# A change to a kernel

A Trainium2 kernel in raw Bass. Each change is traced through the code before it is run; then its result is given, and at the end why.

## The inputs

From the reference program:

~~~python
D_MODEL = 1024
BATCH = 1
SEQ = 512
DEPTH = 1
HEAD_DIM = 64
N_HEADS_SB = 8
N_HEADS_FOX = 8
D_SB = N_HEADS_SB * HEAD_DIM
D_FOX = N_HEADS_FOX * HEAD_DIM
D_MIX = D_SB + D_FOX
D_IN = 3 * D_SB + 3 * D_FOX + N_HEADS_FOX
D_FF = 2816
D_PLE = 256
BLOCK_Q = 128
EPS = 1e-6
FFN_RES_WEIGHT = 0.5
FORGET_BIAS_INIT = 3.0
kernel_name = "hybrid_stickbreak_fox_macaron_block"
_drawn_inputs = setup_inputs
def setup_inputs(seed: int = 0) -> dict:
    key = jax.random.key(seed)
    ks = iter(jax.random.split(key, 32))
    def dense(shape, fan_in):
        return jax.random.normal(next(ks), (DEPTH,) + shape, jnp.float32) * (fan_in ** -0.5)
    def gain(dim):
        return 1.0 + 0.02 * jax.random.normal(next(ks), (DEPTH, dim), jnp.float32)
    inp = {}
    inp["x"] = jax.random.normal(next(ks), (BATCH, SEQ, D_MODEL), jnp.float32)
    inp["p"] = jax.random.normal(next(ks), (DEPTH, BATCH, SEQ, D_PLE), jnp.float32)
    inp["ffn1_pre_g"] = gain(D_MODEL)
    inp["ffn1_w_gate"] = dense((D_MODEL, D_FF), D_MODEL)
    inp["ffn1_w_up"] = dense((D_MODEL, D_FF), D_MODEL)
    inp["ffn1_w_down"] = dense((D_FF, D_MODEL), D_FF)
    inp["ffn1_post_g"] = gain(D_MODEL)
    inp["mix_pre_g"] = gain(D_MODEL)
    inp["w_in"] = dense((D_MODEL, D_IN), D_MODEL)
    inp["b_forget"] = FORGET_BIAS_INIT + 0.5 * jax.random.normal(next(ks), (DEPTH, N_HEADS_FOX), jnp.float32)
    inp["sb_group_g"] = gain(D_SB)
    inp["fox_group_g"] = gain(D_FOX)
    inp["w_out"] = dense((D_MIX, D_MODEL), D_MIX)
    inp["mix_post_g"] = gain(D_MODEL)
    inp["ffn2_pre_g"] = gain(D_MODEL)
    inp["ffn2_w_gate"] = dense((D_MODEL, D_FF), D_MODEL)
    inp["ffn2_w_up"] = dense((D_MODEL, D_FF), D_MODEL)
    inp["ffn2_w_down"] = dense((D_FF, D_MODEL), D_FF)
    inp["ffn2_post_g"] = gain(D_MODEL)
    inp["ple_pre_g"] = gain(D_MODEL)
    inp["w_ple_gate"] = dense((D_MODEL, D_MODEL), D_MODEL)
    inp["w_ple_proj"] = dense((D_PLE, D_MODEL), D_PLE)
    inp["ple_post_g"] = gain(D_MODEL)
    return inp
def setup_inputs(seed=0):
    import zlib
    import numpy as np
    out = dict(_drawn_inputs(seed))
    spreads = {}
    factors = {'ffn1_pre_g': 3.938,
     'ffn1_post_g': 5.565,
     'mix_pre_g': 3.333,
     'sb_group_g': 23.919,
     'fox_group_g': 24.442,
     'mix_post_g': 12.32,
     'ffn2_pre_g': 24.019,
     'ffn2_post_g': 37.685,
     'ple_pre_g': 33.9,
     'ple_post_g': 24.111}
    for name, (base, spread) in spreads.items():
        noise = np.random.default_rng([zlib.crc32(name.encode()), seed]).standard_normal(out[name].shape)
        drawn = base * np.exp(spread * noise) if base else spread * noise
        out[name] = __import__('jax').numpy.asarray(drawn.astype(out[name].dtype))
    for name, factor in factors.items():
        out[name] = (out[name] * factor).astype(out[name].dtype)
    return out
~~~

## The kernel

This version passes the check below. Parts that the changes do not touch are left out, as marked.

~~~python
import concourse.bass as bass
from concourse import mybir
from contextlib import ExitStack
P = 128
SEQ = 512
D = 1024
DC = D // P
FF = 2816
FC = FF // P
HEADS = 8
HD = 64
TILES = HEADS // 2
D_PLE = 256
TB = SEQ // P
EPS = 1e-6
MASKED = -1e30
GAINS = [("ffn1_pre_g", 8), ("ffn1_post_g", 8), ("mix_pre_g", 8), ("sb_group_g", 4), ("fox_group_g", 4),
         ("mix_post_g", 8), ("ffn2_pre_g", 8), ("ffn2_post_g", 8), ("ple_pre_g", 8), ("ple_post_g", 8)]
GAIN_AT = {}
GAIN_ROWS = 0
for _name, _rows in GAINS:
    GAIN_AT[_name] = GAIN_ROWS
    GAIN_ROWS += _rows
SLOTS = 4
STEP_UNITS = 8
STEPS = FC // 2
UP_UNITS = STEPS * STEP_UNITS
DOWN_UNITS = 2 * FC
TILE_UNITS = 12
OUT_UNITS = 16
EARLY = 6
TAIL_STEPS = 2
BODY_STEPS = STEPS - TAIL_STEPS
TAIL_UNITS = 4 * TAIL_STEPS
PLE_UNITS = 20
U_UP = [0, UP_UNITS + DOWN_UNITS + TILES * TILE_UNITS + OUT_UNITS]
U_DOWN = [u + UP_UNITS for u in U_UP]
# ... lines 38 to 44 stand in the diff
Z_W = [512, 512, 256]
Z_COLS = sum(Z_W)
L_AT = {3: (0, 0, 512), 2: (1, 0, 384), 0: (1, 384, 128), 1: (2, 0, 256)}
# ... lines 48 to 51 left out
def build(nc, t, out):
    f32, f32r = mybir.dt.float32, mybir.dt.float32r
    ALU, ACT, AX = mybir.AluOpType, mybir.ActivationFunctionType, mybir.AxisListType.X
    MUL, ADD, SUB, MAX, MIN = ALU.mult, ALU.add, ALU.subtract, ALU.max, ALU.min
    def ds(start, size):
        return bass.ds(start, size)
    with ExitStack() as ctx:
        def sb(name, shape, dt=f32):
            return ctx.enter_context(nc.sbuf_tensor(name, shape, dt))
        def sem(name):
            return ctx.enter_context(nc.semaphore(name))
# ... lines 63 to 65 left out
        xg = sb("xg", [P, 2, DC, SEQ], f32r)
# ... lines 67 to 73 left out
        gains = sb("gains", [P, GAIN_ROWS])
        ident = sb("ident", [P, P])
# ... lines 76 to 82 left out
        cols = sb("cols", [P, 4, TB])
# ... lines 84 to 111 left out
        gains_in = scratch[0:GAIN_ROWS, 1536:1536 + P]
        const_in = scratch[:, 0:5 * P].rearrange("p (i n) -> p i n", n=P)
        scan_ones = el[0:HEADS, 0:SEQ]
        fz, fa, fl = (spf[0:HEADS, 0:SEQ], spf[0:HEADS, SEQ:2 * SEQ], pr[0:HEADS, 0:SEQ])
        bank = [ctx.enter_context(nc.psum_tensor(f"bank{i}", [P, SEQ], f32)) for i in range(8)]
        Z, O_BANK, G_BANK, L_BANKS, T_BANK = bank[0:3], bank[3], bank[4], [bank[5], bank[6]], bank[7]
        gains_loaded, b_loaded, wf_loaded, p_loaded = map(sem, ("gains_loaded", "b_loaded", "wf_loaded", "p_loaded"))
        x_loaded = [sem(f"x_loaded{i}") for i in range(2)]
        raw_loaded = [sem(f"raw_loaded{i}") for i in range(SLOTS)]
        raw_loaded_2nd = [sem(f"raw_loaded_2nd{i}") for i in range(SLOTS)]
        w_hi, w_lo, w_used = sem("w_hi"), sem("w_lo"), sem("w_used")
        zeroed, consts, const_hi = sem("zeroed"), sem("consts"), sem("const_hi")
        gains_t, gains_ready, x_t = sem("gains_t"), sem("gains_ready"), sem("x_t")
        x_ready, xg_hi, xg_lo = sem("x_ready"), sem("xg_hi"), sem("xg_lo")
        squared, acc_zero, added, summed, ln_done, rms_ready = map(sem, (
            "squared", "acc_zero", "added", "summed", "ln_done", "rms_ready"))
        gate_out, up_out, silu_done, h_f, h_hi_s, h_lo_s = map(sem, (
            "gate_out", "up_out", "silu_done", "h_full", "h_hi", "h_lo"))
        y_done, y_copied, y_scaled = sem("y_done"), sem("y_copied"), sem("y_scaled")
        wf_zero, wf_hi, wf_lo, f_done, f_step, f_act, f4_ready = map(sem, (
            "wf_zero", "wf_hi", "wf_lo", "f_done", "f_step", "f_act", "f4_ready"))
        hold_ready, qk_hi, qk_lo, v_t, v_hi, v_lo = map(sem, (
            "hold_ready", "qk_hi", "qk_lo", "v_t", "v_hi", "v_lo"))
        z_done, absz, exp_z, lnz, sp_full, sp_hi, sp_lo, tri_done, a_exp, a_hi, a_lo = map(sem, (
            "z_done", "absz", "exp_z", "lnz", "sp_full", "sp_hi", "sp_lo", "tri_done", "a_exp", "a_hi", "a_lo"))
        aug_ready, l_done, neg_max, p_exp, rcp, p_scaled, pt_done, pt_hi, pt_lo = map(sem, (
            "aug_ready", "l_done", "neg_max", "p_exp", "rcp", "p_scaled", "pt_done", "pt_hi", "pt_lo"))
        o_done, o_hi, o_out = sem("o_done"), sem("o_hi"), sem("o_out")
        y_half, y_out = sem("y_half"), sem("y_out")
        p_t, p_copied, p_hi, p_lo = sem("p_t"), sem("p_copied"), sem("p_hi"), sem("p_lo")
        ple_loaded = [sem(f"ple_loaded{i}") for i in range(2)]
        ple_hi, ple_lo, g_post_loaded = sem("ple_hi"), sem("ple_lo"), sem("g_post_loaded")
        e_done, e_copied, gate_done, sig_done, e_out, e_squared, eg_out = map(sem, (
            "e_done", "e_copied", "gate_done", "sig_done", "e_out", "e_squared", "eg_out"))
        pre_ln, pre_ready, post_sum, post_ln, post_ready = map(sem, (
            "pre_ln", "pre_ready", "post_sum", "post_ln", "post_ready"))
        xt_done, out_ready = sem("xt_done"), sem("out_ready")
        out_stored = [sem(f"out_stored{i}") for i in range(4)]
# ... lines 150 to 155 stand in the diff
                sp.dma_start(x_in[:, :, c], x_rows[:, :, c]).then_inc(x_loaded[half], 16)
            w_in = t["w_in"][0].rearrange("(k p) n -> p k n", p=P)
            def load_unit(u, slot, src, k):
                if not isinstance(u, int) or u >= SLOTS:
                    sp.wait_ge(w_lo, u - SLOTS + 1)
                dst = w_raw[:, slot, :].rearrange("p (k n) -> p k n", k=k)
# ... lines 162 to 174 stand in the diff
            w_pp = t["w_ple_proj"][0].rearrange("(k p) n -> p k n", p=P)
            def load_ple(i, slot, src):
                if not isinstance(i, int) or i >= 2:
                    sp.wait_ge(ple_lo, i - 1)
                sp.dma_start(ple_raw[slot].unsqueeze(1), src).then_inc(ple_loaded[slot], 16)
            def load_gates(step):
                for i in range(2):
                    load_ple(2 * step + i, i, w_pg[:, ds(step - 2, 1), 512 * i:512 * i + 512])
            def load_down(f):
# ... lines 184 to 191 stand in the diff
                else:
                    step(0)
                    sp.wait_ge(h_lo_s, 4 * STEPS)
                    for s in range(1, 3):
                        for i in range(2):
                            load_ple(2 * s - 2 + i, i, w_pp[:, i:i + 1, 512 * (s - 1):512 * s])
                        step(s)
                    with sp.Fori(3, BODY_STEPS) as s:
# ... lines 200 to 202 left out
                for j in range(TAIL_UNITS):
                    half, c = divmod(j, 2 * TAIL_STEPS)
# ... lines 205 to 207 left out
            sp.dma_start(b_col[:, :], t["b_forget"][0].rearrange("(h o) -> h o", o=1)).then_inc(b_loaded, 16)
            sp.dma_start(wf_raw, w_in[:, :, 6 * 512:6 * 512 + HEADS]).then_inc(wf_loaded, 16)
            load_down(0)
            w_six = w_in[:, :, 0:6 * 512].rearrange("p k (c n) -> p k c n", n=512)
            for j, (kp, cp) in enumerate(MIX_FIRST):
                u = U_MIX + j
                sp.wait_ge(w_lo, u - SLOTS + 1)
                for k, loaded in enumerate((raw_loaded, raw_loaded_2nd)):
                    sp.dma_start(w_raw[:, u % SLOTS, 256 * k:256 * k + 256].rearrange("p (c n) -> p c n", c=2),
                                 w_six[:, 2 * kp + k, 2 * cp:2 * cp + 2, 0:P]).then_inc(loaded[u % SLOTS], 16)
# ... lines 218 to 227 left out
            sp.wait_ge(x_ready, 3 * DC)
            sp.dma_start(p_in, t["p"][0, 0].rearrange("(b p) d -> p b d", p=P)).then_inc(p_loaded, 16)
            load_down(1)
            load_gates(BODY_STEPS)
            sp.wait_ge(x_ready, 4 * DC)
            sp.dma_start(g_post, t["ple_post_g"][0].partition_broadcast(P)).then_inc(g_post_loaded, 16)
            for r in range(2 * TB):
                b, half = divmod(r, 2)
                sp.wait_ge(out_ready, r + 1)
                sp.dma_start(out[0, b * P:(b + 1) * P, 512 * half:512 * half + 512], sig[r % 4]).then_inc(out_stored[r % 4], 16)
            for i in range(4):
                sp.wait_ge(out_stored[i], 32)
# ... lines 240 to 286 left out
        def w_slot(p, slot, first, size=P):
            return w_r[:, p, slot, first:first + size]
        @block.scalar
        def _(act):
# ... lines 291 to 300 left out
            def ahead(base, i, stride, j):
                slot = (base + j) % SLOTS
                if isinstance(i, int):
                    u = base + stride * i + j
                    if u + SLOTS < UNITS:
                        split_hi(u + SLOTS, u % SLOTS, after=u + 1)
                else:
                    split_hi(16 * ((base + j) // SLOTS + 2) + i * (4 * stride), slot, after=base + j + 1 + stride * i)
# ... lines 309 to 327 left out
            def up(f, pre_bank):
                n = N_FFN1_PRE if f == 0 else N_FFN2_PRE
                def step(s, first=False, p_copy=False):
                    for j in range(EARLY if first else 0, STEP_UNITS):
                        ahead(U_UP[f], s, STEP_UNITS, j)
                        if p_copy and j == 5:
                            for c in range(2):
                                act.wait_ge(p_t, c + 1)
                                act.activation(pT[c], bank[6 + c][:, :], ACT.Copy).then_inc(p_copied, 1)
                        if first and j == 6:
                            factor(n, 0, pre_bank, D)
                    for a in range(2):
                        at = 2 * s + (2 * STEPS * f + a + 1)
                        act.wait_ge(gate_out, at)
                        act.activation(gu[a], gu[a], ACT.Silu).then_inc(silu_done, 1)
                    for a in range(2):
                        at = 2 * s + (2 * STEPS * f + a + 1)
                        act.wait_ge(h_f, at)
                        act.activation(H[0][:, ds(2 * s + a, 1), :], gu[2 + a].unsqueeze(1), ACT.Copy).then_inc(h_hi_s, 1)
# ... lines 347 to 350 left out
            def split_ple(i, slot, used):
                act.wait_ge(w_used, used)
                act.wait_ge(ple_loaded[slot], 8 * (i - slot) + 16)
                act.activation(w_ple[0][:, ds(i, 1), :], ple_raw[slot].unsqueeze(1), ACT.Copy).then_inc(ple_hi, 1)
            def down(f):
# ... lines 356 to 358 left out
                def step(s):
                    if f == 1:
                        for i in range(2):
                            split_ple(2 * s - 2 + i, i, U_DOWN[f] + 4 * s)
                    for j in range(4):
                        ahead(U_DOWN[f], s, 4, j)
                for j in range(4):
                    ahead(U_DOWN[f], 0, 4, j)
                if f == 1:
                    act.wait_ge(p_copied, 2)
                    act.wait_ge(w_used, U_DOWN[1])
# ... lines 370 to 378 left out
                for m in range(4):
                    if m == 3:
                        act.wait_ge(w_used, base + 4)
# ... lines 382 to 389 left out
                for m in range(4, 8):
                    if m == 7:
                        act.wait_ge(w_used, base + 8)
# ... lines 393 to 397 left out
            def qk_split(tile, kind):
                act.wait_ge(hold_ready, 6 * tile + 3 * kind + 2)
                for name, c in ((("q_sb", 0), ("k_sb", 1)), (("q_fx", 3), ("k_fx", 4)))[kind]:
                    act.activation(qk[name][0], hold[:, c, :], ACT.Copy).then_inc(qk_hi, 1)
            def v_split(tile, kind):
                act.wait_ge(v_t, 2 * tile + kind + 1)
                act.activation(v_r[("v_sb", "v_fx")[kind]][0], (T_BANK, O_BANK)[kind][:, :], ACT.Copy).then_inc(v_hi, 1)
            def mixer_start():
                for j in range(EARLY, 9):
                    ahead(U_MIX, 0, TILE_UNITS, j)
                    if j == EARLY:
                        act.wait_ge(wf_zero, 2)
                        act.wait_ge(wf_loaded, 16)
# ... lines 411 to 416 stand in the diff
                act.wait_ge(f_act, 1)
# ... lines 418 to 434 stand in the diff
                    hd = 2 * j + hh
                    rows = slice(HD * hh, HD * hh + HD)
                    def unit(x):
                        if more:
                            ahead(U_MIX + TILE_UNITS, j, TILE_UNITS, 6 * hh + x)
# ... lines 440 to 453 left out
                    def softmax_exp(i, b):
                        lb, at, w = L_AT[b]
                        src = L_BANKS[lb % 2][:, at:at + w]
                        first = 512 * lb + at
# ... lines 458 to 476 left out
                    def out_hi(kind, gain):
                        act.wait_ge(o_done, 2 * hd + kind + 2)
# ... lines 479 to 487 left out
                                       ACT.Copy).then_inc(pt_hi, 1)
                    unit(4)
                    if hh == 1 and more:
# ... lines 491 to 504 stand in the diff
                        ahead(base, 0, stride, k - 2)
                return between
            prep(0, N_FFN1_PRE, "ffn1_pre_g", None, early(U_UP[0], STEP_UNITS))
            up(0, bank[7])
            down(0)
            prep(1, N_MIX_PRE, "mix_pre_g", U_DOWN[0], early(U_MIX, TILE_UNITS))
# ... lines 511 to 532 left out
            def e_copy(r):
                act.wait_ge(e_done, r + 1)
                half, b = divmod(r, TB)
                act.activation(e_tok[TB * half + b], bank[PROJ_BANK[r]][:, :], ACT.Copy).then_inc(e_copied, 1)
# ... lines 537 to 546 left out
            act.activation(cols[:, 0, :], bank[0][:, 0:TB], ACT.Ln, bias=eps_col[:, :], scale=1.0 / D).then_inc(pre_ln, 1)
            act.wait_ge(pre_ln, 1)
            act.activation(cols[:, 0, :], cols[:, 0, :], ACT.Exp, scale=-0.5).then_inc(pre_ready, 1)
            act.wait_ge(pre_ready, 1)
            act.wait_ge(x_ready, 4 * DC)
            act.wait_ge(ple_lo, PLE_UNITS)
            act.wait_ge(added, 8 * N_PLE_PRE + 8)
            for b in range(TB):
                for half in range(2):
# ... lines 556 to 559 left out
                    act.activation(sig[r % 4], bank[GATE_BANK[r]][:, :], ACT.Sigmoid, scale=cols[:, 0, b:b + 1]).then_inc(sig_done, 1)
                for half in range(2):
# ... lines 562 to 565 left out
                    act.activation(sq[:, half, :], e_tok[TB * half + b], ACT.Square,
                                   accum_out=cols[:, 1 + half, b:b + 1]).then_inc(e_squared, 1)
# ... lines 568 to 572 left out
        def _(dve):
# ... lines 574 to 577 left out
            def ahead(base, i, stride, j):
                if isinstance(i, int) and base + stride * i + j + SLOTS >= UNITS:
                    return
                slot = (base + j + (stride * i if isinstance(i, int) else 0)) % SLOTS
                lo_of(base + j + SLOTS + 1 + stride * i, slot)
# ... lines 583 to 619 left out
            def up(f):
                n = N_FFN1_PRE if f == 0 else N_FFN2_PRE
                def step(s, st, first=False):
                    for j in range(EARLY if first else 0, STEP_UNITS):
                        ahead(U_UP[f], s, STEP_UNITS, j)
                    banks = bank[4 * st:4 * st + 4]
                    if first:
                        dve.wait_ge(rms_ready, n + 1)
                    done = U_UP[f] + STEP_UNITS + STEP_UNITS * s
                    dve.wait_ge(w_used, done)
                    for a in range(2):
                        dve.tensor_tensor(gu[a], banks[a][:, :], rms[:, 0, :], MUL).then_inc(gate_out, 1)
                    for a in range(2):
                        dve.tensor_tensor(gu[2 + a], banks[2 + a][:, :], rms[:, 0, :], MUL).then_inc(up_out, 1)
                    for a in range(2):
                        at = 2 * s + (2 * STEPS * f + a + 1)
                        dve.wait_ge(silu_done, at)
                        dve.wait_ge(up_out, at)
                        dve.tensor_tensor(gu[2 + a], gu[a], gu[2 + a], MUL).then_inc(h_f, 1)
                    for a in range(2):
                        at = 2 * s + (2 * STEPS * f + a + 1)
                        dve.wait_ge(h_hi_s, at)
                        dve.tensor_tensor(H[1][:, ds(2 * s + a, 1), :], gu[2 + a].unsqueeze(1),
                                          plain(H[0][:, ds(2 * s + a, 1), :]), SUB).then_inc(h_lo_s, 1)
# ... lines 644 to 651 left out
            def down(f):
# ... lines 653 to 675 left out
                for j in range(4, 7):
                    ahead(base, 0, 4, j)
                if f == 1:
                    for i in range(2):
                        ple_lo_row(PLE_UNITS - 2 + i, i)
# ... lines 681 to 687 stand in the diff
                for i, (name, c) in enumerate(((("q_sb", 0), ("k_sb", 1)), (("q_fx", 3), ("k_fx", 4)))[kind]):
                    dve.wait_ge(qk_hi, 4 * tile + (2 * kind + i + 1))
                    dve.tensor_tensor(qk[name][1], hold[:, c, :], plain(qk[name][0]), SUB).then_inc(qk_lo, 1)
            def v_split(tile, kind):
                name = ("v_sb", "v_fx")[kind]
                dve.wait_ge(v_hi, 2 * tile + kind + 1)
                dve.tensor_tensor(v_r[name][1], (T_BANK, O_BANK)[kind][:, :], plain(v_r[name][0]), SUB).then_inc(v_lo, 1)
            def aug_rows(hd):
                for i in range(2):
                    dve.tensor_scalar(aug[i], plain(f4[:, :]), pick[:, i, ds(hd, 1)], pick[:, 1 - i, ds(hd, 1)],
                                      MUL, ADD).then_inc(aug_ready, 1)
            def mixer_start():
                for j in range(EARLY, 9):
                    ahead(U_MIX, 0, TILE_UNITS, j)
                    if j == EARLY:
                        dve.wait_ge(wf_hi, 1)
                        cols = [w.rearrange("p a (k n) -> p (a k) n", n=P)[:, :, 0:HEADS] for w in wf_r]
                        dve.tensor_tensor(cols[1], wf_raw, plain(cols[0]), SUB).then_inc(wf_lo, 1)
                dve.memset(scan_ones, 1.0).then_inc(f_step, 1)
# ... lines 707 to 712 stand in the diff
                dve.wait_ge(f_act, 3)
                dve.tensor_scalar(fz, fz, b_col[:, :], 0.0, ADD, MIN).then_inc(f_step, 1)
                dve.wait_ge(f_step, 2)
# ... lines 716 to 735 stand in the diff
                    rows = slice(HD * hh, HD * hh + HD)
                    def unit(x):
                        if more:
                            ahead(U_MIX + TILE_UNITS, j, TILE_UNITS, 6 * hh + x)
# ... lines 740 to 746 stand in the diff
                        dve.scalar_tensor_tensor(spf[:, c], Z[b][:, 0:Z_W[b]], 0.0, el[:, c], MAX, ADD).then_inc(sp_full, 1)
                    for b in range(3):
                        c = slice(512 * b, 512 * b + Z_W[b])
                        dve.wait_ge(sp_hi, 3 * hd + b + 1)
                        dve.tensor_tensor(sp_r[1][:, c], spf[:, c], plain(sp_r[0][:, c]), SUB).then_inc(sp_lo, 1)
                    if hh == 0:
                        v_split(j, 1)
# ... lines 754 to 761 left out
                    def normalise(i, b):
# ... lines 763 to 767 left out
                        dve.tensor_scalar(pr[:, c], pr[:, c], stat[:, 2, b:b + 1], None, MUL).then_inc(p_scaled, 1)
# ... lines 769 to 788 left out
                    def out_lo(kind, gain):
                        at = 8 * N_SB + 2 * hd + kind
                        dve.wait_ge(o_hi, 2 * hd + kind + 1)
                        dve.wait_ge(squared, at + 1)
                        dve.scalar_tensor_tensor(oT[1][rows, ds(j + 4 * kind, 1), :].squeeze(1), O_BANK[rows, :],
                                                 gains[rows, ds(GAIN_AT[gain] + j, 1)],
                                                 plain(oT[0][rows, ds(j + 4 * kind, 1), :].squeeze(1)), MUL, SUB).then_inc(o_out, 1)
# ... lines 796 to 802 left out
                    unit(4)
                    if hh == 1 and more:
                        v_split(j + 1, 0)
# ... lines 806 to 818 stand in the diff
            for k in range(DC + 1):
                if k < DC:
                    dve.wait_ge(x_t, k + 1)
                    dve.tensor_copy(xT[:, k, :], bank[k][:, :]).then_inc(x_ready, 1)
# ... lines 823 to 828 stand in the diff
                   "mix_pre_g", early(U_MIX, TILE_UNITS))
            mixer_start()
            dve.sem_inc(o_out, 1)
# ... lines 832 to 835 left out
            def out_pair(i, st):
                banks = bank[4 * st:4 * st + 4]
                for half in range(2):
                    for q in (2 * half, 2 * half + 1):
                        ahead(U_OUT, i, 4, q)
                    if half == 1 and isinstance(i, int) and i == 0:
                        dve.wait_ge(rms_ready, N_FOX + 1)
                        for a in range(2):
                            dve.tensor_tensor(gu[2 * a], banks[a][:, :], rms[:, 0, :], MUL).then_inc(y_half, 1)
                    if half == 1 or not (isinstance(i, int) and i == 0):
                        dve.wait_ge(w_used, U_OUT + 2 + 2 * half + 4 * i)
                        for a in range(2):
                            dve.tensor_tensor(gu[2 * a + half], banks[2 * half + a][:, :], rms[:, half, :], MUL).then_inc(y_half, 1)
                for a in range(2):
                    dve.wait_ge(y_half, 4 * i + (3 + a))
                    dve.tensor_tensor(y_sb[:, ds(2 * i + a, 1), :].squeeze(1), gu[2 * a], gu[2 * a + 1], ADD).then_inc(y_out, 1)
# ... lines 852 to 865 left out
            for b in range(TB):
                for half in range(2):
                    r = 2 * b + half
                    dve.wait_ge(sig_done, r + 1)
                    dve.tensor_tensor(e_tok[TB * half + b], e_tok[TB * half + b], sig[r % 4], MUL).then_inc(e_out, 1)
# ... lines 871 to 874 left out
                dve.tensor_tensor(cols[:, 3, b:b + 1], cols[:, 1, b:b + 1], cols[:, 2, b:b + 1], ADD).then_inc(post_sum, 1)
                dve.wait_ge(eg_out, 2 * b + 2)
                dve.wait_ge(post_ready, b + 1)
                for half in range(2):
                    r = 2 * b + half
                    dve.wait_ge(xt_done, r + 1)
                    dve.scalar_tensor_tensor(sig[r % 4], sig[r % 4], cols[:, 3, b:b + 1], bank[XT_BANK[r]][:, :], MUL, ADD)\
                       .then_inc(out_ready, 1)
        @block.tensor
        def _(pe):
            def product(dst, w_hi_ap, w_lo_ap, m_hi, m_lo, start, stop):
                pe.matmul(dst, w_hi_ap, m_hi, start=start, stop=False, skip_group_check=True)
                pe.matmul(dst, w_lo_ap, m_hi, start=False, stop=False, skip_group_check=True)
# ... lines 888 to 893 stand in the diff
            def up(f, stage):
                n = N_FFN1_PRE if f == 0 else N_FFN2_PRE
                def step(s, st, number):
                    for q in range(4):
                        for kind in range(2):
                            j = 2 * q + kind
# ... lines 900 to 917 stand in the diff
                                pe.wait_ge(p_loaded, 16)
                                pe.wait_ge(up_out, 4 * STEPS - 2)
                                for c in range(2):
                                    for b in range(TB):
                                        tr = pe.transpose(bank[6 + c][:, b * P:(b + 1) * P], p_in[:, b, c * P:(c + 1) * P],
                                                          ident[:, :])
                                    tr.then_inc(p_t, 1)
                step(0, 0, 0)
# ... lines 926 to 930 left out
            def down(f):
                n = N_FFN1_POST if f == 0 else N_FFN2_POST
                def unit(u, slot, chunk, half, start=False, stop=False):
                    pe.wait_ge(w_lo, u + 1)
                    pe.wait_ge(h_lo_s, 2 * STEPS * f + 1 + chunk)
                    hid = [x[:, ds(chunk, 1), :].squeeze(1) for x in H]
                    for mm in range(4):
                        last = blocks(bank[(4 * half + mm + 4) % 8][:, :], slot, P * mm, hid[0], hid[1], start, stop)
                        if stop and mm < 3:
                            last.then_inc(y_done, 1)
                    last.then_inc(w_used, 1)
# ... lines 942 to 953 stand in the diff
                    unit(u, u % SLOTS, 2 * BODY_STEPS + c, half, stop=c == 2 * TAIL_STEPS - 1)
                pe.wait_ge(y_copied, 4 * f + 1)
                sum_rows(n, bank[4])
            def mixer_start():
                started = set()
                pe.wait_ge(y_copied, 4)
                for j, (kp, cp) in enumerate(MIX_FIRST):
# ... lines 961 to 966 stand in the diff
                            if c not in started:
                                started.add(c)
                                if MIX_BANK[c] == 4:
                                    pe.wait_ge(ln_done, N_FFN1_POST + 1)
                                if MIX_BANK[c] < 4:
                                    pe.wait_ge(x_ready, DC + MIX_BANK[c] + 5)
                            last = blocks(bank[MIX_BANK[c]][:, :], (U_MIX + j) % SLOTS, 256 * kk + P * cc,
                                          xg[:, 0, k, :], xg[:, 1, k, :], k == 0, k == DC - 1)
                    last.then_inc(w_used, 1)
                    if j == 8:
                        sum_rows(N_MIX_PRE, bank[2])
                        pe.wait_ge(xg_lo, 2 * DC)
                        pe.wait_ge(wf_lo, 1)
                        wf = [w.rearrange("p a (k n) -> p (a k) n", n=P) for w in wf_r]
                        for k in range(DC):
# ... lines 982 to 989 stand in the diff
                c, b = ((2, T_BANK), (5, O_BANK))[kind]
                for s in range(TB):
                    last = pe.transpose(b[:, s * P:(s + 1) * P], hold[:, c, s * P:(s + 1) * P], ident[:, :])
                last.then_inc(v_t, 1)
            def mixer_tile(j, more):
                for hh in range(2):
                    hd = 2 * j + hh
                    rows = slice(HD * hh, HD * hh + HD)
                    def project(g, halves=(0, 1)):
                        if not more:
                            return
                        for kh in halves:
                            x = 6 * hh + 2 * g + kh
                            pe.wait_ge(w_lo, U_MIX + TILE_UNITS + x + 1 + TILE_UNITS * j)
                            if kh == 0:
                                pe.wait_ge(hold_ready, 6 + 3 * hh + g + 6 * j)
# ... lines 1006 to 1009 left out
                            last.then_inc(w_used, 1)
# ... lines 1011 to 1014 left out
                    for b in range(3):
                        for c in Z_BANKS[b]:
                            _, at, w = Z_AT[c]
                            dst = Z[b][:, at:at + w]
# ... lines 1019 to 1022 left out
                    if hh == 0:
                        pe.wait_ge(hold_ready, 6 * j + 6)
# ... lines 1025 to 1027 left out
                    def logits(b):
                        lb, at, w = L_AT[b]
                        lbank = L_BANKS[lb % 2]
                        dst = lbank[:, at:at + w]
# ... lines 1032 to 1035 left out
                        return pe.matmul(lbank[:, at + b * P:at + (b + 1) * P], ident_r, mask_fx, start=False, stop=True,
                                         skip_group_check=True)
# ... lines 1038 to 1056 left out
                    def weigh(v, a):
                        for c in range(TB):
                            b, at, w = Z_AT[c]
                            first = 512 * b + at
# ... lines 1061 to 1069 left out
                    for b in range(3):
                        tbank = (T_BANK, L_BANKS[1], L_BANKS[0])[b]
                        for c in Z_BANKS[b]:
                            _, at, w = Z_AT[c]
                            for q in range(c, TB):
                                lb, lat, _ = L_AT[q]
                                first = 512 * lb + lat + c * P
                                last = pe.transpose(tbank[:, at + (q - c) * P:at + (q - c + 1) * P],
                                                    pr[:, first:first + P], ident[:, :])
                        last.then_inc(pt_done, 1)
                    project(2)
                    if hh == 1 and more:
                        pe.wait_ge(pt_lo, 3 * hd + 1)
                        pe.wait_ge(hold_ready, 6 * j + 9)
                        v_transpose(0)
                    pe.wait_ge(pt_lo, 3 * hd + 3)
# ... lines 1086 to 1095 stand in the diff
                for b in range(TB):
                    last = pe.transpose(bank[k][:, b * P:(b + 1) * P], x_in[:, b, k * P:(k + 1) * P], ident[:, :])
                last.then_inc(x_t, 1)
# ... lines 1099 to 1106 left out
            def out_pair(i, st, number):
                for q in range(4):
# ... lines 1109 to 1118 left out
                    last.then_inc(w_used, 1)
# ... lines 1120 to 1131 left out
            for r in range(2 * TB):
                half, b = divmod(r, TB)
                tok = slice(b * P, (b + 1) * P)
                pe.wait_ge(ple_lo, 2 * half + 2)
# ... lines 1136 to 1143 left out
            def gate(r, k):
                b, half = divmod(r, 2)
# ... lines 1146 to 1151 left out
            def x_transpose(r):
                b, half = divmod(r, 2)
# ... lines 1154 to 1194 left out
~~~

## The check

Each version is built for the chip and then run in the instruction-level simulator with its race detector on. The run must end, and the outputs must be finite and agree with the reference within bounds. A version can fail by a data race, a semaphore race, a deadlock, NaN or inf, wrong values, a read of memory that it has not written, or a refusal by the build. The simulator fills memory that was never written with NaN and refuses most reads of bytes that still belong to an earlier tile.

## Change 1, to the kernel above

~~~diff
--- before.py
+++ after.py
@@ -38,7 +38,7 @@
 U_MIX = U_DOWN[0] + DOWN_UNITS
 U_OUT = U_MIX + TILES * TILE_UNITS
 UNITS = U_DOWN[1] + DOWN_UNITS
-MIX_FIRST = [(0, 0), (0, 1), (1, 0), (1, 1), (0, 2), (1, 2), (2, 0), (2, 1), (2, 2), (3, 0), (3, 1), (3, 2)]
+MIX_FIRST = [(0, 0), (0, 1), (1, 0), (1, 1), (0, 2), (1, 2), (2, 0), (2, 1), (3, 0), (3, 1), (2, 2), (3, 2)]
 MIX_BANK = [5, 6, 7, 4, 0, 1]
 Z_AT = {0: (0, 0, 512), 1: (1, 0, 384), 3: (1, 384, 128), 2: (2, 0, 256)}
 Z_BANKS = [[0], [1, 3], [2]]
@@ -150,6 +150,11 @@
         block = ctx.enter_context(nc.Block())
         @block.sync
         def _(sp):
+            def load_gains(names):
+                for name, rows in names:
+                    sp.dma_start(gains_in[GAIN_AT[name]:GAIN_AT[name] + rows, :],
+                                 t[name][0].rearrange("(c p) -> c p", p=P)).then_inc(gains_loaded, 16)
+            load_gains(GAINS[:1])
             x_rows = t["x"][0].rearrange("(b p) d -> p b d", p=P)
             for half in range(2):
                 c = slice(512 * half, 512 * half + 512)
@@ -162,13 +167,21 @@
                 sp.dma_start(dst, src).then_inc(raw_loaded[slot], 16)
             def load_up(f):
                 w = [t[f"ffn{f + 1}_w_{kind}"][0].rearrange("(k p) n -> p k n", p=P) for kind in ("gate", "up")]
+                def step_unit(s, j):
+                    q, kind = divmod(j, 2)
+                    load_unit(U_UP[f] + STEP_UNITS * s + j, j % SLOTS,
+                              w[kind][:, 2 * q:2 * q + 2, ds(s * 256, 256)], 2)
                 def step(s):
-                    for q in range(4):
-                        for kind in range(2):
-                            j = 2 * q + kind
-                            load_unit(U_UP[f] + STEP_UNITS * s + j, j % SLOTS,
-                                      w[kind][:, 2 * q:2 * q + 2, ds(s * 256, 256)], 2)
-                step(0)
+                    for j in range(STEP_UNITS):
+                        step_unit(s, j)
+                if f == 0:
+                    for j in range(SLOTS):
+                        step_unit(0, j)
+                    load_gains(GAINS[1:])
+                    for j in range(SLOTS, STEP_UNITS):
+                        step_unit(0, j)
+                else:
+                    step(0)
                 with sp.Fori(1, STEPS) as s:
                     step(s)
             w_pg = t["w_ple_gate"][0].rearrange("(k p) n -> p k n", p=P)
@@ -184,8 +197,9 @@
                 w = t[f"ffn{f + 1}_w_down"][0].rearrange("(k p) n -> p k n", p=P)
                 def step(s):
                     for j in range(4):
+                        half, c = divmod(j, 2)
                         load_unit(U_DOWN[f] + 4 * s + j, j,
-                                  w[:, ds(2 * s + j // 2, 1), 512 * (j % 2):512 * (j % 2) + 512], 1)
+                                  w[:, ds(2 * s + c, 1), 512 * half:512 * half + 512], 1)
                 if f == 0:
                     with sp.Fori(0, BODY_STEPS) as s:
                         step(s)
@@ -411,6 +425,7 @@
                         act.activation(wf_r[0].rearrange("p a (k n) -> p (a k) n", n=P)[:, :, 0:HEADS], wf_raw,
                                        ACT.Copy).then_inc(wf_hi, 1)
                 factor(N_MIX_PRE, 0, bank[2], D)
+                qk_split(0, 0)
                 act.wait_ge(f4_ready, 1)
                 act.wait_ge(b_loaded, 16)
                 act.activation(fa, fz, ACT.Abs, bias=b_col[:, :]).then_inc(f_act, 1)
@@ -418,17 +433,16 @@
                 act.activation(fa, fa, ACT.Exp, scale=-1.0).then_inc(f_act, 1)
                 act.wait_ge(f_act, 2)
                 act.activation(fa, fa, ACT.Ln, bias=1.0).then_inc(f_act, 1)
+                ahead(U_MIX, 0, TILE_UNITS, 9)
                 act.wait_ge(f_step, 4)
                 act.activation(f4[0:HEADS, :], fl, ACT.Copy).then_inc(f_act, 1)
                 act.wait_ge(f_act, 4)
                 act.activation(f4[64:64 + HEADS, :], plain(f4[0:HEADS, :]), ACT.Copy, scale=-1.0).then_inc(f_act, 1)
                 act.wait_ge(f_step, 5)
                 act.activation(f4[96:96 + HEADS, :], plain(f4[32:32 + HEADS, :]), ACT.Copy, scale=-1.0).then_inc(f_act, 1)
-                ahead(U_MIX, 0, TILE_UNITS, 9)
-                qk_split(0, 0)
                 ahead(U_MIX, 0, TILE_UNITS, 10)
+                v_split(0, 0)
                 ahead(U_MIX, 0, TILE_UNITS, 11)
-                v_split(0, 0)
                 qk_split(0, 1)
             def mixer_tile(j, more):
                 for hh in range(2):
@@ -491,14 +505,11 @@
                         v_split(j + 1, 0)
                     unit(5)
                     out_hi(1, "fox_group_g")
-            for name, n in GAINS:
-                act.dma_start(gains_in[GAIN_AT[name]:GAIN_AT[name] + n, :],
-                              t[name][0].rearrange("(c p) -> c p", p=P)).then_inc(gains_loaded, 16)
             act.wait_ge(consts, CONSTS)
             act.activation(const_r[:, :, :], const_in, ACT.Copy).then_inc(const_hi, 1)
             for u in range(SLOTS):
                 split_hi(u, u)
-            act.wait_ge(gains_ready, 2)
+            act.wait_ge(gains_ready, 1)
             def early(base, stride):
                 def between(k):
                     if k >= 2:
@@ -681,7 +692,7 @@
                 for m in range(4, 8):
                     add(n + 1, 8 * n + m, par=m % 2)
                 ahead(base, 0, 4, 7)
-            def hold_tile_column(c, src, at):
+            def hold_tile_column(c, src):
                 scale = HD ** -0.5 if c in (0, 3) else 1.0
                 dve.scalar_tensor_tensor(hold[:, c, :], src, scale, rms[:, 0, :], MUL, MUL).then_inc(hold_ready, 1)
             def qk_split(tile, kind):
@@ -707,6 +718,12 @@
                 dve.wait_ge(rms_ready, N_MIX_PRE + 1)
                 dve.memset(acc[:, 0, :], 0.0).then_inc(acc_zero, 1)
                 dve.memset(acc[:, 1, :], 0.0).then_inc(acc_zero, 1)
+                def hold_pair(cp, used):
+                    dve.wait_ge(w_used, U_MIX + used)
+                    for c in (2 * cp, 2 * cp + 1):
+                        hold_tile_column(c, bank[MIX_BANK[c]][:, :])
+                hold_pair(0, 9)
+                qk_split(0, 0)
                 dve.wait_ge(f_done, 1)
                 dve.tensor_tensor(fz, bank[3][0:HEADS, :], rms[0:HEADS, 0, :], MUL).then_inc(f4_ready, 1)
                 dve.wait_ge(f4_ready, 1)
@@ -716,20 +733,18 @@
                 dve.tensor_tensor(fz, fz, fa, SUB).then_inc(f_step, 1)
                 dve.wait_ge(f_step, 3)
                 dve.tensor_tensor_scan(fl, scan_ones, fz, 0.0, MUL, ADD).then_inc(f_step, 1)
+                hold_pair(1, 10)
                 dve.wait_ge(f_act, 4)
                 dve.wait_ge(f_step, 4)
                 dve.tensor_tensor(f4[32:32 + HEADS, :], fl, plain(f4[0:HEADS, :]), SUB).then_inc(f_step, 1)
-                for j in range(9, TILE_UNITS):
-                    ahead(U_MIX, 0, TILE_UNITS, j)
-                    dve.wait_ge(w_used, U_MIX + j + 1)
-                    for c in (2 * (j - 9), 2 * (j - 9) + 1):
-                        hold_tile_column(c, bank[MIX_BANK[c]][:, :], 0)
-                    if j == 9:
-                        qk_split(0, 0)
-                v_split(0, 0)
-                qk_split(0, 1)
+                ahead(U_MIX, 0, TILE_UNITS, 9)
                 dve.wait_ge(f_act, 6)
                 aug_rows(0)
+                ahead(U_MIX, 0, TILE_UNITS, 10)
+                v_split(0, 0)
+                hold_pair(2, 12)
+                ahead(U_MIX, 0, TILE_UNITS, 11)
+                qk_split(0, 1)
             def mixer_tile(j, more):
                 for hh in range(2):
                     hd = 2 * j + hh
@@ -740,7 +755,7 @@
                     def project_out(g):
                         if more:
                             dve.wait_ge(w_used, U_MIX + TILE_UNITS + 6 * hh + 2 * g + 2 + TILE_UNITS * j)
-                            hold_tile_column(3 * hh + g, G_BANK[:, :], 0)
+                            hold_tile_column(3 * hh + g, G_BANK[:, :])
                     for b in range(3):
                         c = slice(512 * b, 512 * b + Z_W[b])
                         dve.wait_ge(lnz, 3 * hd + b + 1)
@@ -806,13 +821,9 @@
                     unit(5)
                     project_out(2)
                     out_lo(1, "fox_group_g")
+            first = GAINS[0][1]
             dve.wait_ge(gains_t, 1)
-            dve.tensor_copy(gains[:, :], bank[0][:, 0:GAIN_ROWS]).then_inc(gains_ready, 1)
-            dve.wait_ge(gains_ready, 1)
-            post = gains[:, GAIN_AT["ffn1_post_g"]:GAIN_AT["ffn1_post_g"] + DC]
-            dve.tensor_scalar(post, post, 0.5, None, MUL)
-            post = gains[:, GAIN_AT["ffn2_post_g"]:GAIN_AT["ffn2_post_g"] + DC]
-            dve.tensor_scalar(post, post, 0.5, None, MUL).then_inc(gains_ready, 1)
+            dve.tensor_copy(gains[:, 0:first], bank[7][:, 0:first]).then_inc(gains_ready, 1)
             for u in range(SLOTS):
                 lo_of(u + 1, u)
             first_units = early(U_UP[0], STEP_UNITS)
@@ -823,6 +834,12 @@
                 if k:
                     low(0, k - 1, "ffn1_pre_g")
                     first_units(k - 1)
+            dve.wait_ge(gains_t, 2)
+            dve.tensor_copy(gains[:, first:GAIN_ROWS], bank[4][:, first:GAIN_ROWS]).then_inc(gains_ready, 1)
+            dve.wait_ge(gains_ready, 2)
+            for name in ("ffn1_post_g", "ffn2_post_g"):
+                post = gains[:, GAIN_AT[name]:GAIN_AT[name] + DC]
+                dve.tensor_scalar(post, post, 0.5, None, MUL).then_inc(gains_ready, 1)
             up(0)
             down(0)
             into_x(1, N_FFN1_POST, "ffn1_post_g", lambda m: y_low[:, m, :] if m < 4 else bank[m - 4][:, :],
@@ -888,6 +905,14 @@
                 return pe.matmul(dst, w_hi_ap, m_lo, start=False, stop=stop, skip_group_check=True)
             def blocks(dst, slot, col, m_hi, m_lo, start, stop):
                 return product(dst, w_slot(0, slot, col), w_slot(1, slot, col), m_hi, m_lo, start, stop)
+            def first_blocks(k_at, dsts, slot, cols):
+                pe.wait_ge(xg_hi, k_at + 1)
+                for dst, col in zip(dsts, cols):
+                    pe.matmul(dst, w_slot(0, slot, col), xg[:, 0, 0, :], start=True, stop=False, skip_group_check=True)
+                    pe.matmul(dst, w_slot(1, slot, col), xg[:, 0, 0, :], start=False, stop=False, skip_group_check=True)
+                pe.wait_ge(xg_lo, k_at + 1)
+                for dst, col in zip(dsts, cols):
+                    pe.matmul(dst, w_slot(0, slot, col), xg[:, 1, 0, :], start=False, stop=False, skip_group_check=True)
             def sum_rows(n, s_bank, slot=0):
                 pe.wait_ge(added, 8 * n + 8)
                 pe.matmul(s_bank[:, :], ones[:, :], acc[:, slot, :], start=True, stop=True).then_inc(summed, 1)
@@ -900,18 +925,28 @@
                             pe.wait_ge(w_lo, U_UP[f] + j + 1 + STEP_UNITS * s)
                             if number == 0 and j == 0 and f == 0:
                                 pe.wait_ge(x_ready, 4)
+                            if number == 1 and j == 0 and f == 0:
+                                pe.wait_ge(gains_ready, 4)
                             if number == 1 and j == 1:
                                 pe.wait_ge(ln_done, n + 1)
                             if number >= 2 and q == 0:
                                 pe.wait_ge(up_out, 2 * STEPS * f + 2 * s - 2)
                             for kk in range(2):
                                 k = 2 * q + kk
+                                if number == 0 and j == 0 and k == 0:
+                                    first_blocks(DC * stage, [bank[a][:, :] for a in range(2)], 0, [0, P])
+                                    continue
                                 if number == 0:
                                     pe.wait_ge(xg_lo, DC * stage + k + 1)
                                 for a in range(2):
                                     last = blocks(bank[4 * st + 2 * kind + a][:, :], j % SLOTS, 256 * kk + P * a,
                                                   xg[:, 0, k, :], xg[:, 1, k, :], k == 0, k == DC - 1)
                             last.then_inc(w_used, 1)
+                            if number == 0 and f == 0 and j == 4:
+                                pe.wait_ge(gains_loaded, 16 * len(GAINS))
+                                pe.wait_ge(x_ready, 5)
+                                pe.transpose(bank[4][:, 0:GAIN_ROWS], gains_in, ident[0:GAIN_ROWS, 0:GAIN_ROWS])\
+                                  .then_inc(gains_t, 1)
                             if number == 0 and j == 6:
                                 sum_rows(n, bank[7])
                             if number == 3 and f == 1 and j == 3:
@@ -942,12 +977,13 @@
                 if f == 1:
                     pe.wait_ge(p_copied, 2)
                 for j in range(4):
-                    if j < 2:
-                        pe.wait_ge(up_out, 2 * STEPS * f + 20 + 2 * j)
-                    unit(U_DOWN[f] + j, j, j // 2, j % 2, start=j < 2)
+                    half, c = divmod(j, 2)
+                    if c == 0:
+                        pe.wait_ge(up_out, 2 * STEPS * f + 20 + 2 * half)
+                    unit(U_DOWN[f] + j, j, c, half, start=c == 0)
                 with pe.Fori(1, BODY_STEPS) as s:
                     for j in range(4):
-                        unit(U_DOWN[f] + j + 4 * s, j, 2 * s + j // 2, j % 2)
+                        unit(U_DOWN[f] + j + 4 * s, j, 2 * s + j % 2, j // 2)
                 for j in range(TAIL_UNITS):
                     half, c = divmod(j, 2 * TAIL_STEPS)
                     u = U_DOWN[f] + 4 * BODY_STEPS + j
@@ -961,6 +997,10 @@
                     pe.wait_ge(w_lo, U_MIX + j + 1)
                     for kk in range(2):
                         k = 2 * kp + kk
+                        if j == 0 and k == 0:
+                            started.update((0, 1))
+                            first_blocks(DC, [bank[MIX_BANK[c]][:, :] for c in range(2)], U_MIX % SLOTS, [0, P])
+                            continue
                         pe.wait_ge(xg_lo, DC + k + 1)
                         for cc in range(2):
                             c = 2 * cp + cc
@@ -982,8 +1022,9 @@
                             last = product(bank[3][:, :], wf[0][:, k, :], wf[1][:, k, :], xg[:, 0, k, :], xg[:, 1, k, :],
                                            k == 0, k == DC - 1)
                         last.then_inc(f_done, 1)
-                pe.wait_ge(hold_ready, 3)
-                v_transpose(0)
+                    if j == 10:
+                        pe.wait_ge(hold_ready, 3)
+                        v_transpose(0)
                 pe.wait_ge(hold_ready, 6)
                 pe.wait_ge(f4_ready, 1)
             def v_transpose(kind):
@@ -1086,10 +1127,11 @@
                     pe.wait_ge(o_out, 2 * hd + 2)
                     weigh(v_r["v_fx"], pt_r)
             pe.wait_ge(consts, CONSTS)
-            pe.wait_ge(gains_loaded, 16 * len(GAINS))
-            pe.transpose(bank[0][:, 0:GAIN_ROWS], gains_in, ident[0:GAIN_ROWS, 0:GAIN_ROWS]).then_inc(gains_t, 1)
+            pe.wait_ge(gains_loaded, 16)
+            rows = GAINS[0][1]
+            pe.transpose(bank[7][:, 0:rows], gains_in[0:rows, :], ident[0:rows, 0:rows]).then_inc(gains_t, 1)
             for k in range(DC):
-                if k == 0:
+                if k == 7:
                     pe.wait_ge(gains_ready, 1)
                 if k % 4 == 0:
                     pe.wait_ge(x_loaded[k // 4], 16)
~~~

### Trace

1. Hunks, in order.
- `MIX_FIRST`: the last units are reordered.
- SP: `load_gains` sends `GAINS[:1]` first and the other nine after raw units 0 to 3. All of them increment `gains_loaded`.
- `load_down` takes units in half, chunk order.
- ACT `mixer_start`: `qk_split(0, 0)`, the `ahead` calls and `v_split(0, 0)` move.
- ACT start: its ten gain DMAs go, and `gains_ready` is awaited at 1.
- DVE: `hold_tile_column` loses an argument, `hold_pair` is added, and the tail of `mixer_start` is rearranged.
- DVE: gains are copied in two parts, from bank 7 and bank 4. `gains_ready` now ends at 4.
- PE: `first_blocks` is added, and a second gains transpose goes into bank 4 at j == 4. `down` is reordered.
- PE: `v_transpose(0)` runs after j == 10. The first gains transpose, into bank 7, waits on `gains_loaded` 16.

2. `MIX_FIRST` units by cp: cp 0 has indices 0, 2, 6, 8; cp 1 has 1, 3, 7, 9; cp 2 has 4, 5, 10, 11. `hold_pair(0, 9)`, `hold_pair(1, 10)` and `hold_pair(2, 12)` wait for exactly the last unit of each pair. Within each cp, kp runs 0, 1, 2, 3, so start at k == 0 and stop at k == 7 hold. SP reads the same list, so weights and products agree.

3. `load_gains` order on SP. The queue issues gain DMA 0 (`ffn1_pre_g`, 8 rows, +16), two x DMAs, raw units 0 to 3, then nine gain DMAs (+16 each). Does SP wait anywhere between DMA 0 and DMA 1? `load_unit` waits only under `not isinstance(u, int) or u >= SLOTS`; with u = 0, 1, 2, 3 the test is false. The x DMAs have no printed wait between them and the units. Hence DMA 1 may be in flight while DMA 0 is unfinished.

4. The consumer is PE: `pe.wait_ge(gains_loaded, 16)`, then the transpose of `gains_in[0:rows, :]` with rows = 8. The full total is 160, and the old code waited for `16 * len(GAINS)` = 160, which only all ten can produce. The new threshold is 16 out of a possible 160.
Can other increments meet it? The Trainium skill's DMA page says that each participating engine adds its own increment, that an HWDGE DMA using k engines gets 16 − k at once, and that issue order does not give completion order. For 8-row APs k can be 8 if the outer dims decide it. DMA 0 then contributes 8 at once and DMA 1 another 8, reaching 16 with none of DMA 0's data landed. Even without that split, one whole later DMA gives 16. The suspicion stands.

5. Does anything else order the later nine DMAs behind PE's wait? PE's preceding wait is `consts`, produced by setup and not by SP. SP waits for neither `gains_t` nor `gains_ready` before `load_gains(GAINS[1:])`; its first wait is at u = 4, `w_lo` 1, after those DMAs. Nothing orders their increments after the wait at 16. The surrounding code separates such cases: `raw_loaded[slot]`, `raw_loaded_2nd`, `x_loaded[half]`. The finding is a wait that different increments can satisfy.

6. Bank 7: the first gains transpose writes its columns 0 to 7. DVE copies them and raises `gains_ready` to 1. The x transpose of k = 7 also writes bank 7, but `if k == 7: pe.wait_ge(gains_ready, 1)` closes that.

7. Second gains transpose: after unit j = 4, PE waits for 160, which is exact, and for `x_ready` 5, meaning bank 4's x copy is finished. DVE waits for `gains_t` 2 and copies columns 8 onward. Count: `gains_ready` 1, 2, then two scalings make 4. PE step 1, which writes banks 4 to 7, waits for 4. Could DVE block PE before j = 4? DVE's `first_units` calls come before the copy and supply the early low parts up to EARLY = 6, so unit 4 is available. Whether other code reuses the scratch columns at 1536 before then lies in omitted lines.

8. `down` order. j = 0, 1 are half 0 with chunks 0, 1; j = 2, 3 are half 1. Loads use `2 * s + c` and column 512·half, and PE uses `2 * s + j % 2`, `j // 2`, the same mapping. For s = 1, j = 3 both give chunk 3, half 1. Start is at j = 0 and j = 2, with `up_out` 20 and 22 for f = 0: 20 frees banks 4 to 7 after step 9, and 22 frees banks 0 to 3 after step 10. This closes.

9. `first_blocks`: each destination gets hi·hi (start), lo·hi, then hi·lo with `xg_lo`. These are the same three products as `product`. The two columns are separate banks (0 and 1, or 5 and 6), so one start cannot clear the other's bits. In the mixer, banks 5 and 6 need neither the bank 4 nor the below-4 wait. The sum is unchanged.

10. Mixer cycle check. After PE unit 8, `w_used` reaches U_MIX + 9; `sum_rows` leads to `rms_ready`, then DVE holds columns 0 and 1 (`hold_ready` 2), ACT makes `qk_hi` 1 and 2, and DVE subtracts. PE continues through the forget product and unit 9. `hold_pair(1, 10)` gives `hold_ready` 4. PE unit 10 needs `w_lo` U_MIX + 11, already supplied by `ahead` up to j = 8 (unit 12). Then `hold_ready` 3 frees bank 7, since column 2 was read from it, and `v_transpose(0)` raises `v_t` to 1.
ACT reaches `ahead` 10 after `f_step` 5, and needs `w_used` U_MIX + 11, which PE gives before its transpose. DVE's `v_split` waits for `v_hi` 1, and ACT gives it. `hold_pair(2, 12)` gives 6, which ACT's `qk_split(0, 1)` awaits at 5. No cycle appears.

11. Weighing. The reordered mixer is the largest edit, yet its counts close. The fault met first is at the start of PE's program: the `gains_loaded` wait at 16, with nine unordered DMAs incrementing the same semaphore. It follows from the program order on SP under every schedule, and a detector that tracks which increments may meet a wait should flag it. The unlanded `gains_in` read is its consequence, so a data race ranks second. The forecast is a semaphore race.

Verdict before the run: it fails with a semaphore race (chance of passing: 6 in 100).

### Result

The version failed with a semaphore race.

~~~text
SemaphoreRace: PE (I-3672) waits for semaphore $100 gains_loaded >= 16, which can be met by SP (I-52) (incremented it to 16) and also by SP (I-61) (incremented it to 64): on hardware the wait may pass after either.
~~~

## Trying a fix

Steps 3 to 5 found it: PE (I-3672) waits for `gains_loaded` >= 16, met by SP I-52 at 16 or SP I-61 at 64. The later loads need their own count. A second semaphore supplies it without stalling SP; no other printed wait has this slip.

~~~diff
--- before.py
+++ after.py
@@ -117,4 +117,5 @@
         Z, O_BANK, G_BANK, L_BANKS, T_BANK = bank[0:3], bank[3], bank[4], [bank[5], bank[6]], bank[7]
         gains_loaded, b_loaded, wf_loaded, p_loaded = map(sem, ("gains_loaded", "b_loaded", "wf_loaded", "p_loaded"))
+        first_gain_loaded = sem("first_gain_loaded")
         x_loaded = [sem(f"x_loaded{i}") for i in range(2)]
         raw_loaded = [sem(f"raw_loaded{i}") for i in range(SLOTS)]
@@ -151,9 +152,9 @@
         @block.sync
         def _(sp):
-            def load_gains(names):
+            def load_gains(names, loaded):
                 for name, rows in names:
                     sp.dma_start(gains_in[GAIN_AT[name]:GAIN_AT[name] + rows, :],
-                                 t[name][0].rearrange("(c p) -> c p", p=P)).then_inc(gains_loaded, 16)
-            load_gains(GAINS[:1])
+                                 t[name][0].rearrange("(c p) -> c p", p=P)).then_inc(loaded, 16)
+            load_gains(GAINS[:1], first_gain_loaded)
             x_rows = t["x"][0].rearrange("(b p) d -> p b d", p=P)
             for half in range(2):
@@ -178,5 +179,5 @@
                     for j in range(SLOTS):
                         step_unit(0, j)
-                    load_gains(GAINS[1:])
+                    load_gains(GAINS[1:], gains_loaded)
                     for j in range(SLOTS, STEP_UNITS):
                         step_unit(0, j)
@@ -944,5 +945,5 @@
                             last.then_inc(w_used, 1)
                             if number == 0 and f == 0 and j == 4:
-                                pe.wait_ge(gains_loaded, 16 * len(GAINS))
+                                pe.wait_ge(gains_loaded, 16 * (len(GAINS) - 1))
                                 pe.wait_ge(x_ready, 5)
                                 pe.transpose(bank[4][:, 0:GAIN_ROWS], gains_in, ident[0:GAIN_ROWS, 0:GAIN_ROWS])\
@@ -1128,5 +1129,5 @@
                     weigh(v_r["v_fx"], pt_r)
             pe.wait_ge(consts, CONSTS)
-            pe.wait_ge(gains_loaded, 16)
+            pe.wait_ge(first_gain_loaded, 16)
             rows = GAINS[0][1]
             pe.transpose(bank[7][:, 0:rows], gains_in[0:rows, :], ident[0:rows, 0:rows]).then_inc(gains_t, 1)
~~~

`first_gain_loaded` receives one DMA's 16 and PE waits for 16. `gains_loaded` receives nine times 16, and PE waits for all 144. The second transpose also reads the first eight rows, which PE's own earlier wait covers. The patch adds one semaphore and no wait, so no new cycle arises. The remaining risk is a second fault that this race hid: left-out code sharing scratch near column 1536, or the reordered mixer. Chance of passing: 81 in 100.

The patched version passed the check.

The run confirms that the race is gone, and that the patched version ends with finite outputs within the bounds; it was not run on a chip. The patch cures the fault: each of the two waits asks for the full total of its own semaphore. It adds no wait and gives up no part of the change; it costs one more semaphore. An SP wait for `gains_loaded` 16 before `load_gains(GAINS[1:])` would also order the later increments, at the price of holding SP there.

## Why change 1 failed

The rule is this: an increment that a wait did not count, but that could stand in for one that it did, is safe only when it is ordered after the wait, or after the increments that the wait counted. The message states the breach, and the Trainium skill's DMA page gives the hardware reason. Before the change the only printed wait on the semaphore was `16 * len(GAINS)`, the full total, which no smaller set of DMAs can reach.

The fault could also be met on a chip (not run). Completion is not in issue order, and that page reports stale reads when DMAs in flight share a semaphore. PE could transpose `gains_in` rows that have not landed.

The trace in hindsight. The forecast was right, and steps 3 to 5 decided it. The patched version keeps the reordered mixer, `first_blocks`, the new `down` order and the bank 7 and bank 4 transposes, and it passes, so the checks that steps 6 to 10 made of them are borne out in the simulator. Step 7 left the other uses of the scratch columns at 1536 to omitted lines; the pass settles that for the simulator too. The data race that step 11 ranked second was not reported in either run.

To carry over. When a wait asks for less than the full total of its semaphore, check each increment that it does not count and that could, alone or with others, stand in for one that it does or for a part of a DMA's: it must be ordered after the wait, or after the increments that the wait counts. If such an increment is ordered after neither, it can stand in for one that was meant.
